# A change to a kernel

A Trainium2 kernel in Tile. Each change is traced through the code before it is run; then its result is given, and at the end why.

## The inputs

From the reference program:

~~~python
D_MODEL = 1024
BATCH = 1
SEQ = 256
DEPTH = 2
CTX_LEN = 256
GRID_W = 64
HEAD_DIM = 64
ROPE_BASE = 10000.0
BLOCK = 128
A_HEADS = 8
A_KV = 2
WINDOW = 128
B_HEADS = 8
B_KV = 2
LRU_WIDTH = D_MODEL
LRU_BLOCKS = 16
LRU_BLOCK_DIM = LRU_WIDTH // LRU_BLOCKS
CONV_W = 4
LRU_C = 8.0
D_FF = 4 * D_MODEL
N_BRANCH = 3
ALPHA = (2 * DEPTH) ** 0.25
BETA = (8 * DEPTH) ** -0.25
LN_EPS = 1e-5
RMS_EPS = 1e-6
NEG_INF = -1e30
IN_COLS = (A_HEADS + 2 * A_KV + B_HEADS + 2 * B_KV) * HEAD_DIM + 2 * LRU_WIDTH + N_BRANCH * D_MODEL
kernel_name = "hybrid_parallel_gated_dit_block"
_drawn_inputs = setup_inputs
def setup_inputs(seed: int = 0) -> dict:
    key = jax.random.key(seed)
    ks = jax.random.split(key, 32)
    f32 = jnp.float32
    L = DEPTH
    bd = LRU_BLOCK_DIM
    def nrm(k, shape, scale):
        return jax.random.normal(k, shape, f32) * scale
    u = jax.random.uniform(ks[17], (L, 2, LRU_WIDTH), f32, 0.9, 0.999)
    p = u ** (1.0 / LRU_C)
    c_lam = jnp.log(p) - jnp.log1p(-p)
    return {
        "x": nrm(ks[0], (BATCH, SEQ, D_MODEL), 1.0),
        "c": nrm(ks[1], (BATCH, D_MODEL), 1.0),
        "ctx": nrm(ks[2], (BATCH, CTX_LEN, D_MODEL), 1.0),
        "c_ctx": nrm(ks[3], (D_MODEL,), 1.0),
        "w_ada": nrm(ks[4], (L, D_MODEL, 6 * D_MODEL), D_MODEL ** -0.5),
        "b_ada": nrm(ks[5], (L, 6 * D_MODEL), 0.02),
        "w_in": nrm(ks[6], (L, D_MODEL, IN_COLS), D_MODEL ** -0.5),
        "a_sink": nrm(ks[7], (L, A_HEADS), 0.5),
        "b_q_gain": 1.0 + nrm(ks[8], (L, HEAD_DIM), 0.02),
        "b_k_gain": 1.0 + nrm(ks[9], (L, HEAD_DIM), 0.02),
        "c_conv_w": nrm(ks[10], (L, CONV_W, LRU_WIDTH), CONV_W ** -0.5),
        "c_conv_b": nrm(ks[11], (L, LRU_WIDTH), 0.02),
        "c_wr": nrm(ks[12], (L, 2, LRU_BLOCKS, bd, bd), bd ** -0.5),
        "c_br": nrm(ks[13], (L, 2, LRU_WIDTH), 0.02),
        "c_wi": nrm(ks[14], (L, 2, LRU_BLOCKS, bd, bd), bd ** -0.5),
        "c_bi": nrm(ks[15], (L, 2, LRU_WIDTH), 0.02),
        "c_lam": c_lam,
        "w_br_a": nrm(ks[18], (L, A_HEADS * HEAD_DIM, D_MODEL), BETA * (A_HEADS * HEAD_DIM) ** -0.5),
        "w_br_b": nrm(ks[19], (L, B_HEADS * HEAD_DIM, D_MODEL), BETA * (B_HEADS * HEAD_DIM) ** -0.5),
        "w_br_c": nrm(ks[20], (L, LRU_WIDTH, D_MODEL), BETA * LRU_WIDTH ** -0.5),
        "w_out": nrm(ks[21], (L, D_MODEL, D_MODEL), BETA * D_MODEL ** -0.5),
        "ln1_g": 1.0 + nrm(ks[22], (L, D_MODEL), 0.02),
        "ln1_b": nrm(ks[23], (L, D_MODEL), 0.02),
        "w_ff1": nrm(ks[24], (L, D_MODEL, D_FF), D_MODEL ** -0.5),
        "w_ff2": nrm(ks[25], (L, D_FF, D_MODEL), BETA * D_FF ** -0.5),
        "ln2_g": 1.0 + nrm(ks[26], (L, D_MODEL), 0.02),
        "ln2_b": nrm(ks[27], (L, D_MODEL), 0.02),
    }
def setup_inputs(seed=0):
    import zlib
    import numpy as np
    out = dict(_drawn_inputs(seed))
    spreads = {}
    factors = {'a_sink': 179.496,
     'b_q_gain': 30.032,
     'b_k_gain': 29.766,
     'c_conv_b': 3.864,
     'c_br': 51.4,
     'c_bi': 25.645}
    for name, (base, spread) in spreads.items():
        noise = np.random.default_rng([zlib.crc32(name.encode()), seed]).standard_normal(out[name].shape)
        drawn = base * np.exp(spread * noise) if base else spread * noise
        out[name] = __import__('jax').numpy.asarray(drawn.astype(out[name].dtype))
    for name, factor in factors.items():
        out[name] = (out[name] * factor).astype(out[name].dtype)
    return out
~~~

## The kernel

This version passes the check below. Parts that the changes do not touch are left out, as marked.

~~~python
from collections import deque
from contextlib import ExitStack
import concourse.bass as bass
import concourse.tile as tile
from concourse import mybir
from concourse._compat import with_exitstack
F32 = mybir.dt.float32
F32R = mybir.dt.float32r
AF = mybir.ActivationFunctionType
ALU = mybir.AluOpType
AX = mybir.AxisListType
D = 1024
KD = D // 128
SEQ = 256
T = 2 * SEQ
DEPTH = 2
HD = 64
FF = 4 * D
ALPHA = (2 * DEPTH) ** 0.25
LN_EPS = 1e-5
RMS_EPS = 1e-6
CTX, LAT = slice(0, SEQ), slice(SEQ, T)
BOTH = slice(0, T)
COL = dict(qA=0, kvA=512, qB=768, kvB=1280, xr=1536, yr=2560, g=3584)
VEC = {}
def _vec_layout():
    groups = [[("b_ada", 96)],
# ... lines 28 to 30 left out
    for gi, grp in enumerate(groups):
        r = 0
        for n, k in grp:
            VEC[n] = (gi, r, k, gi * 128 + r)
            r += k
    return groups
_VEC_GROUPS = _vec_layout()
class Kern:
    def __init__(self, tc, es, a):
        self.tc, self.nc, self.a = tc, tc.nc, a
        ec = es.enter_context
        self.pc = ec(tc.tile_pool(name="const", bufs=1))
        self.pl = ec(tc.tile_pool(name="layer", bufs=2))
# ... lines 44 to 49 stand in the diff
        self.pe = 0.0
        self.flags = set()
        self.bg = deque()
        self.bg_next = 0.0
        self.hi_act = True
    def g(self, name, dt=F32, shape=(128, T)):
        return self.pg.tile(list(shape), dt, tag="g", name=name)
    def ps(self, name):
        return self.pp.tile([128, 512], F32, tag="ps", name=name)
    def sm(self, name, n):
        return self.psm.tile([128, n], F32, tag="sm", name=name)
    def mm(self, out, lhsT, rhs, start, stop, cost=None, **kw):
        n = rhs.free_size()
        self.pe += cost if cost is not None else max(n * 0.42, 107)
        self.nc.tensor.matmul(out, lhsT, rhs, start=start, stop=stop, **kw)
    def tp(self, out, in_):
        if in_.dtype != F32:
            in_ = in_.bitcast(F32)
        self.pe += 107
        self.nc.tensor.transpose(out, in_, self.ident)
    def copy(self, eng, out, in_):
        if eng == "a":
            self.nc.scalar.copy(out, in_)
        elif eng == "v":
            self.nc.vector.tensor_copy(out, in_)
        else:
            self.nc.gpsimd.tensor_copy(out, in_)
    def split(self, hi, lo, src, eng="a"):
        self.copy(eng, hi, src)
        self.nc.vector.tensor_tensor(lo, src, hi.bitcast(F32), op=ALU.subtract)
# ... lines 80 to 82 left out
    def vr(self, name, i, n):
        c = VEC[name][3] + i
        return self.vt[:, c:c + n]
    def plan_units(self):
        a, U = self.a, []
        def cols(w, c0, r0=0, k=KD):
            return w[r0:r0 + 128 * k, c0:c0 + 256].rearrange("(k p) c -> p k c", p=128)
        for l in range(DEPTH):
            win = a["w_in"][l]
            order = [("xr", 0), ("xr", 1), ("yr", 0), ("yr", 1)] if l else [("xr", 0), ("yr", 0), ("xr", 1), ("yr", 1)]
            for n, b in order + [("xr", 2), ("yr", 2), ("xr", 3), ("yr", 3)]:
                U.append(((l, n, b), cols(win, COL[n] + 256 * b), KD))
            for n in ("kvA", "kvB"):
                U.append(((l, n), cols(win, COL[n]), KD))
            for n, gr in (("qA", 0), ("qA", 1), ("qB", 0), ("qB", 1)):
                U.append(((l, n, gr), cols(win, COL[n] + 256 * gr), KD))
            for j, br in enumerate("abc"):
# ... lines 100 to 105 stand in the diff
            f1 = lambda q: [((l, "f1", q, n), cols(a["w_ff1"][l], 1024 * q + 256 * n), KD) for n in range(4)]
            f2 = lambda q: [((l, "f2", q, n), cols(a["w_ff2"][l], 256 * n, 1024 * q), KD) for n in range(4)]
            U += f1(0) + f1(1) + f2(0) + f1(2) + f2(1) + f1(3) + f2(2) + f2(3)
        self.units = U
        self.u_dma = self.u_split = 0
        self.u_cur = -1
        self.raw, self.wt = {}, {}
        self.pieces = deque()
    def emit_dma(self, upto):
        while self.u_dma <= min(upto, len(self.units) - 1):
            i = self.u_dma
            _, src, k = self.units[i]
            raw = self.pr.tile([128, KD, 256], F32, tag="raw", name="raw")
            self.nc.sync.dma_start(out=raw[:, 0:k, :], in_=src)
            self.raw[i] = raw
            self.u_dma += 1
    def queue_split(self, i):
        if i >= len(self.units) or i < self.u_split:
            return
        assert i == self.u_split
        self.u_split += 1
        k = self.units[i][2]
        whi = self.pw.tile([128, KD, 256], F32R, tag="w", name="whi")
        wlo = self.pw.tile([128, KD, 256], F32R, tag="w", name="wlo")
        self.wt[i] = (whi, wlo)
        raw = self.raw.pop(i)
        for p in range(0, k, 2):
            def piece(p=p):
                self.split(whi[:, p:p + 2, :], wlo[:, p:p + 2, :], raw[:, p:p + 2, :],
                           "a" if self.hi_act else "v")
            self.pieces.append(piece)
    def flush_pieces(self):
        while self.pieces:
            self.pieces.popleft()()
    def take(self, key, prefetch=True):
# ... lines 141 to 153 stand in the diff
        self.ada_step()
        self.emit_dma(i + 2)
        self.queue_split(i + 1)
        self.emit_dma(i + 3 if not self.ada_q else i + 2)
        self.n_tick = 0
    def tick(self):
        self.n_tick += 1
        if self.pieces and self.n_tick % 3 == 1:
            self.pieces.popleft()()
        if self.bg and self.pe >= self.bg_next:
            self.bg_step()
    def bg_step(self):
        cost, f = self.bg.popleft()
        f()
        self.bg_next = self.pe + cost
# ... lines 169 to 199 stand in the diff
        pt = self.ps("ps_adaT")
# ... lines 201 to 247 stand in the diff
                    for s, src in ((0, a["c_ctx"]), (1, a["c"].rearrange("o d -> (o d)"))):
                        nc.scalar.dma_start(out=t[r + 8 * s:r + 8 * s + 8, :], in_=src.rearrange("(k p) -> k p", p=128))
                else:
                    src = a[n]
                    names = " ".join("abc"[:len(src.shape) - 1])
                    nc.scalar.dma_start(out=t[r:r + k, :],
                                        in_=src.rearrange(f"{names} (k p) -> ({names} k) p", p=128))
            vrow.append(t)
# ... lines 256 to 262 stand in the diff
            p = self.ps("ps_vec")
            nc.tensor.transpose(p[:, 0:n], t[0:n, :], self.ident[0:n, 0:n])
            nc.vector.tensor_copy(self.vt[:, 128 * gi:128 * gi + n], p[:, 0:n])
            if gi == 2:
                self.silu = pc.tile([128, KD, 32], F32, name="silu")
                nc.vector.memset(self.silu, 0.0)
                cc = self.vr("cc", 0, 16)
                sg = self.sm("sg", 16)
                nc.scalar.activation(sg, cc, AF.Sigmoid)
                nc.vector.tensor_tensor(self.silu[:, :, 0:2].rearrange("p k s -> p s k"),
                                        cc.rearrange("p (s k) -> p s k", s=2),
                                        sg.rearrange("p (s k) -> p s k", s=2), op=ALU.mult)
        self.x = []
        for k in range(KD):
            p = self.ps("ps_x")
            for t in range(4):
                self.tp(p[:, 128 * t:128 * t + 128], xin[t // 2][:, t % 2, 128 * k:128 * k + 128])
            xt = self.g("xT")
            self.copy("av"[k % 2], xt, p)
            self.x.append(xt)
        self.ones = pc.tile([128, 32], F32, name="ones")
        nc.vector.memset(self.ones, 1.0)
        self.comb = pc.tile([128, 128], F32, name="comb")
        nc.vector.memset(self.comb, 1.0 / (32 * D))
        self.eps_ln = pc.tile([128, 1], F32, name="eps_ln")
        nc.vector.memset(self.eps_ln, LN_EPS / ALPHA ** 2)
        self.eps_rms = pc.tile([128, 1], F32, name="eps_rms")
        nc.vector.memset(self.eps_rms, RMS_EPS)
        self.rc = pc.tile([128, 2, HD], F32, name="rc")
        self.rs = pc.tile([128, 2, HD], F32, name="rs")
        nc.scalar.dma_start(out=self.rc, in_=a["k_cos"])
        nc.scalar.dma_start(out=self.rs, in_=a["k_sin"])
        self.mask = pc.tile([128, 2, 128], F32, name="mask")
        nc.scalar.dma_start(out=self.mask, in_=a["k_mask"])
        self.gw = [[pc.tile([128, 4, 128], F32R, name=f"gw{i}{x}") for x in range(2)] for i in range(2)]
        zero = self.g("zero")
        nc.vector.memset(zero, 0.0)
        for t2 in self.gw:
            for t in t2:
                nc.gpsimd.tensor_copy(t, zero.rearrange("p (a b) -> p a b", a=4))
        lam = self.vr("c_lam", 0, 32)
# ... lines 304 to 308 left out
        self.sp = pc.tile([128, 32], F32, name="sp8")
        self.spn = pc.tile([128, 32], F32, name="sp8n")
        vv = nc.vector
        vv.tensor_scalar(ab, lam, -1.0, None, op0=ALU.mult)
        vv.tensor_tensor(ab, ab, lam, op=ALU.max)
        nc.scalar.activation(e, ab, AF.Exp, scale=-1.0)
        vv.tensor_scalar(s, e, 2.0, None, op0=ALU.add)
        vv.reciprocal(s, s)
        vv.tensor_tensor(y, e, s, op=ALU.mult)
        vv.tensor_tensor(y2, y, y, op=ALU.mult)
        vv.memset(s, 1.0 / 19)
        for n in range(17, 0, -2):
            vv.tensor_tensor(s, s, y2, op=ALU.mult)
            vv.tensor_scalar(s, s, 1.0 / n, None, op0=ALU.add)
        vv.tensor_tensor(s, s, y, op=ALU.mult)
        vv.tensor_scalar(ab, lam, -1.0, 0.0, op0=ALU.mult, op1=ALU.max)
        vv.scalar_tensor_tensor(s, s, 2.0, ab, op0=ALU.mult, op1=ALU.add)
        vv.tensor_scalar(self.sp, s, 8.0, None, op0=ALU.mult)
        vv.tensor_scalar(self.spn, s, -8.0, None, op0=ALU.mult)
        self.xd = self.pd.tile([KD, 128, T], F32, name="xd")
        self.ycd = self.pd.tile([KD, 128, T], F32, name="ycd")
    def layer_consts(self, l):
        nc, a = self.nc, self.a
        self.sink = self.pl.tile([128, 8], F32, tag="sink", name="sink")
        nc.sync.dma_start(out=self.sink, in_=a["a_sink"][l].partition_broadcast(128))
        self.nsink = self.pl.tile([128, 8], F32, tag="nsink", name="nsink")
        nc.vector.tensor_scalar(self.nsink, self.sink, -1.0, None, op0=ALU.mult)
        self.tab = {}
        for n in "qk":
            gt = self.pl.tile([128, HD], F32, tag="gain" + n, name="gain" + n)
            nc.sync.dma_start(out=gt, in_=a[f"b_{n}_gain"][l].partition_broadcast(128))
            tc_ = self.pl.tile([128, 2, HD], F32, tag="tabc" + n, name="tabc" + n)
            ts_ = self.pl.tile([128, 2, HD], F32, tag="tabs" + n, name="tabs" + n)
            gp = gt.rearrange("p (h r i) -> p h r i", h=2, r=2)
            for t in range(2):
                nc.gpsimd.tensor_tensor(tc_[:, t, :], self.rc[:, t, :], gt, op=ALU.mult)
                sv = self.rs[:, t, :].rearrange("p (h r i) -> p h r i", h=2, r=2)
                ov = ts_[:, t, :].rearrange("p (h r i) -> p h r i", h=2, r=2)
                for r in range(2):
                    nc.gpsimd.tensor_tensor(ov[:, :, r, :], sv[:, :, r, :], gp[:, :, 1 - r, :], op=ALU.mult)
            self.tab[n] = (tc_, ts_, gt)
    def cm(self, w, xs, cols, b, k=KD, name="ps_cm"):
        whi, wlo = w
        n = cols.stop - cols.start
        p = self.ps(name)
        o = p[:, 0:n]
        bs = slice(128 * b, 128 * b + 128)
        for i in range(k):
            xhi, xlo = xs[i]
            self.mm(o, whi[:, i, bs], xhi[:, cols], i == 0, False)
            self.mm(o, whi[:, i, bs], xlo[:, cols], False, False)
            self.mm(o, wlo[:, i, bs], xhi[:, cols], False, i == k - 1)
            self.tick()
            yield
        self.out = o
    def cm_now(self, *args, **kw):
# ... lines 365 to 386 stand in the diff
                                    in_=self.a[n][l, d, 2 * c:2 * c + 2].rearrange("b k e -> (b k) e"))
        hi, lo = self.gw[c % 2]
        for b in range(2):
            s = slice(64 * b, 64 * b + 64)
            nc.gpsimd.tensor_copy(hi[s, :, s], raw[s])
            nc.gpsimd.tensor_tensor(lo[s, :, s], raw[s], hi[s, :, s].bitcast(F32), op=ALU.subtract)
        return hi, lo
    def conv(self, l, c, p, cols):
# ... lines 395 to 399 left out
        r3 = p.rearrange("p (s t) -> p s t", t=SEQ)
        x3 = xc.rearrange("p (s t) -> p s t", t=SEQ)
        nc.scalar.activation(xc, p, AF.Identity, scale=w(1), bias=self.v("c_conv_b", 8 * l + c))
        for j, d in ((0, -1), (2, 1), (3, 2)):
            lo_, n = max(0, -d), SEQ - abs(d)
            o = x3[:, :, lo_:lo_ + n]
            nc.vector.scalar_tensor_tensor(o, r3[:, :, lo_ + d:lo_ + d + n], w(j), o, op0=ALU.mult, op1=ALU.add)
        self.split(hi, lo, xc, "v")
    def gates(self, l, c):
        nc = self.nc
        whi, wlo = self.lw.pop(c)
        xc, hi, lo = self.xc[c]
        for d in range(2):
            ps = []
            for j in range(2):
                p = self.ps("ps_gate")
                i = 2 * d + j
                self.mm(p, whi[:, i, :], hi, True, False)
                self.mm(p, whi[:, i, :], lo, False, False)
                self.mm(p, wlo[:, i, :], hi, False, True)
                ps.append(p)
            r, ig = self.g("lru_r"), self.g("lru_i")
            n = 16 * l + 8 * d + c
            nc.scalar.activation(r, ps[0], AF.Sigmoid, bias=self.v("c_br", n))
            nc.scalar.activation(ig, ps[1], AF.Sigmoid, bias=self.v("c_bi", n))
            self.lr[c, d] = (r, ig)
    LRU_PACE = 700
    def lru_rest(self, l, batch, cols):
        nc, bg = self.nc, self.bg
        st = {}
        cd = [(c, d) for c in batch for d in range(2)]
        n = lambda c, d: 16 * l + 8 * d + c
        for k in cd:
            def f(k=k):
                r, ig = self.lr.pop(k)
                th = self.g("lru_th")
                j = n(*k)
                nc.scalar.activation(th, r, AF.Tanh, scale=self.sp[:, j:j + 1])
                nc.gpsimd.tensor_tensor(ig, ig, self.xc[k[0]][0], op=ALU.mult)
                st[k] = [r, ig, th]
            bg.append((self.LRU_PACE, f))
        for k in cd:
            def f(k=k):
                r, ig, th = st[k]
                j = n(*k)
                nc.scalar.activation(r, r, AF.Exp, scale=self.spn[:, j:j + 1])
                q = self.g("lru_q")
                nc.gpsimd.tensor_tensor(q, r, r, op=ALU.mult)
                st[k].append(q)
            bg.append((self.LRU_PACE, f))
        for k in cd:
            def f(k=k):
                r, ig, th, q = st[k]
                nc.vector.scalar_tensor_tensor(q, q, 1.0, th, op0=ALU.add, op1=ALU.mult)
            bg.append((self.LRU_PACE, f))
        for k in cd:
            def f(k=k):
                r, ig, th, q = st[k]
                nc.scalar.activation(q, q, AF.Sqrt)
                nc.vector.tensor_tensor(ig, ig, q, op=ALU.mult)
            bg.append((self.LRU_PACE, f))
        for c in batch:
# ... lines 462 to 471 left out
            def f(c=c):
                hf, hb = st.pop((c, 0))[3], st.pop((c, 1))[3]
# ... lines 474 to 483 left out
        cols = BOTH if l == 0 else LAT
# ... lines 485 to 569 left out
        for st in zip(*lists):
# ... lines 571 to 581 left out
    def kstack(self, l, br, tb, x):
        nc = self.nc
        ks = self.g("kstk", F32R, (128, 2, 2, 2, HD))
# ... lines 585 to 589 left out
        self.ks[br, tb] = ks
        if all((br, t) in self.ks for t in range(4)):
# ... lines 592 to 600 left out
    def heads(self, l, br, tbs, nh, x_of, tabs, stack):
        xs, lists = {}, []
# ... lines 603 to 641 left out
        br, gr, tb = u
# ... lines 643 to 649 left out
    def s_step(self, u, j0, st):
        nc = self.nc
        br, gr, tb = u
        lat = tb >= 2
        nk, nb = (T, 2) if lat else (SEQ, 1)
        qt = self.qt[u]
        banks = [self.ps("ps_s") for _ in range(nb)]
        sc = [banks[0][:, 0:nk], banks[1][:, 0:nk] if lat else banks[0][:, nk:2 * nk]]
# ... lines 658 to 670 left out
        h0 = 4 * gr + j0
# ... lines 672 to 675 left out
        ps = []
# ... lines 677 to 698 left out
    def pv_step(self, u, kc, st, last):
        br, gr, tb = u
        if kc == 0:
            st["o"] = self.ps("ps_pv")
        t = st["pt"].pop(kc)
        for j in range(2):
            self.mm(st["o"][64 * j:64 * j + 64, 0:256], self.vv[br][:, kc, 64 * gr:64 * gr + 64], t[:, j::2, :],
                    kc == 0, last, cost=228)
        if last:
            for i in range(2):
                self.nc.vector.tensor_copy(self.y[br][2 * gr + i][:, 128 * tb:128 * tb + 128],
                                           st["o"][:, 128 * i:128 * i + 128])
    LAG_Q, LAG_S, LAG_T, PACE_S, PACE_T, DEPTH_U = 1600, 5500, 1300, 3000, 700, 3
    def attention(self, l):
        todo = deque((br, gr, tb) for br in "AB" for gr in range(2) for tb in ((2, 3, 0, 1) if l == 0 else (2, 3)))
# ... lines 714 to 716 left out
        while todo or live:
            now, soonest, step = self.pe, None, None
            for un in live:
                u, st = un["u"], un["st"]
                opts = []
                if un["pv"] < un["t"]:
                    opts.append((un["t_at"][un["pv"]] + self.LAG_T, "pv"))
                if un["s"] == 2 and un["t"] < un["n"]:
                    opts.append((max(un["s_at"] + self.LAG_S, t_next), "t"))
                if un["s"] < 2:
                    opts.append((max(un["q_at"] + self.LAG_Q, s_next), "s"))
                for at, what in opts:
                    if at <= now:
                        step = (un, what)
# ... lines 731 to 734 left out
            if step is None and todo and len(live) < self.DEPTH_U:
                u = todo[0]
                br, gr, tb = u
                if (l, "k", br) in self.flags and (l, "q") + u in self.flags:
# ... lines 739 to 742 left out
                    todo.popleft()
                    self.q_stage(u)
                    live.append(dict(u=u, st=dict(p=[], pt={}, kt=self.kt), s=0, t=0, pv=0, n=4 if tb >= 2 else 2,
                                     t_at=[], q_at=self.pe))
                    yield
                    continue
                if not live:
                    yield "need"
                    continue
            if step is None:
                if self.idle_filler:
                    self.pe = soonest
                else:
                    yield "wait"
                continue
            un, what = step
            u, st = un["u"], un["st"]
            if what == "pv":
                last = un["pv"] == un["n"] - 1
                self.pv_step(u, un["pv"], st, last)
                un["pv"] += 1
                if last:
                    live.remove(un)
                    left[u[0]] -= 1
                    if left[u[0]] == 0:
                        self.flags.add((l, "y", u[0]))
            elif what == "t":
                self.t_step(u, un["t"], st)
                un["t"] += 1
                un["t_at"].append(self.pe)
                t_next = self.pe + self.PACE_T
            else:
                self.s_step(u, 2 * un["s"], st)
                un["s"] += 1
                un["s_at"] = self.pe
                s_next = self.pe + (self.PACE_S if u[2] >= 2 else self.PACE_S / 2)
# ... lines 779 to 784 stand in the diff
        k = KD if br == "c" else KD // 2
        if br == "c":
            src = []
            for c in range(KD):
                t = self.g("yc")
                nc.sync.dma_start(out=t[:, cols], in_=self.ycd[c][:, cols])
                src.append(t)
        else:
            while (l, "y", br.upper()) not in self.flags:
                yield "need"
            src = self.y.pop(br.upper())
        ys = []
        for i in range(k):
            hi, lo = self.g("y_hi", F32R), self.g("y_lo", F32R)
# ... lines 799 to 823 stand in the diff
                    self.m[i] = (hi, lo)
    def residual(self, l, which, i, p, cols, x=None):
        nc = self.nc
# ... lines 827 to 833 stand in the diff
        for k in range(KD):
            j = k % 4
            self.mm(p[32 * j:32 * j + 32, 0:SEQ], self.ones, src[k], k < 4, k >= 4, cost=117, tile_position=(0, 32 * j))
        part = self.g(name)
        self.nc.scalar.copy(part[:, 0:SEQ], p[:, 0:SEQ])
        q = self.ps("ps_mean")
        self.mm(q[:, 0:SEQ], self.comb, part[:, 0:SEQ], True, True, cost=430)
        return q[:, 0:SEQ]
    def layernorm(self, l, which, s, final=False):
        nc = self.nc
        c = (CTX, LAT)[s]
        xs = [self.x[k][:, c] for k in range(KD)]
        mu = self.mean_rows(xs, "lnpart")
        sq = []
        for k in range(KD):
            nc.vector.tensor_tensor(xs[k], xs[k], mu, op=ALU.subtract)
            t = self.g("lnsq")
            nc.scalar.activation(t[:, 0:SEQ], xs[k], AF.Square)
            sq.append(t[:, 0:SEQ])
        var = self.mean_rows(sq, "lnpart")
        rstd = self.g("rstd")[:, 0:SEQ]
        nc.scalar.activation(rstd, var, AF.Sqrt, bias=self.eps_ln)
        nc.vector.reciprocal(rstd, rstd)
# ... lines 857 to 865 stand in the diff
                                    op0=ALU.mult, op1=ALU.add)
    def new_h(self):
        self.hn = [(self.g("h_hi", F32R), self.g("h_lo", F32R)) for _ in range(KD)]
    def tail_units(self, l, name, which, keys, xs, nxt=True):
        if l:
            for key in keys:
                w = self.take(key)
                for b in range(2):
                    p = self.cm_now(w, xs, LAT, b)
                    self.residual(l, which, 2 * key[-1] + b, p, LAT)
# ... lines 876 to 878 left out
        ws = [self.take(keys[0]), self.take(keys[1], prefetch=False)]
        for key, w in zip(keys, ws):
            for b in range(2):
                p = self.cm_now(w, xs, CTX, b)
                self.residual(l, which, 2 * key[-1] + b, p, CTX)
        self.new_h()
        self.layernorm(l, which, 0)
        for j, (key, w) in enumerate(zip(keys, ws)):
            if j:
                self.prefetch()
            for b in range(2):
                p = self.cm_now(w, xs, LAT, b)
                self.residual(l, which, 2 * key[-1] + b, p, LAT)
        self.h = self.hn
    def wout(self, l):
        cols = BOTH if l == 0 else LAT
        self.x = []
        for k in range(KD):
            t = self.g("xT")
            self.nc.sync.dma_start(out=t[:, cols], in_=self.xd[k][:, cols])
            self.x.append(t)
        for n in range(2):
            w = self.take((l, "wo", n))
# ... lines 902 to 905 left out
    def m_hl(self):
        return [self.m[i] for i in range(KD)]
# ... lines 908 to 914 left out
    def mlp(self, l):
        cols = BOTH if l == 0 else LAT
        f = {}
        def f1(q, ns=range(4)):
            for n in ns:
                w = self.take((l, "f1", q, n))
                for b in range(2):
# ... lines 922 to 924 left out
                    f.setdefault(q, []).append(t)
        def f2(q, ns=range(4)):
            for n in ns:
                w = self.take((l, "f2", q, n))
                for b in range(2):
                    self.residual(l, 2, 2 * n + b, self.cm_now(w, f[q], cols, b), cols)
        if l == 0:
            ws = [self.take((l, "f1", 0, 0)), self.take((l, "f1", 0, 1), prefetch=False)]
            f[0] = [(self.g("f_hi", F32R), self.g("f_lo", F32R)) for _ in range(4)]
            for c in (CTX, LAT):
                for j in range(2):
                    if c is LAT and j:
# ... lines 937 to 946 left out
        f.pop(0)
        f1(2)
        f2(1)
        f.pop(1)
        f1(3)
        f2(2)
        f.pop(2)
# ... lines 954 to 958 left out
    def pair(self, main, filler, ratio):
# ... lines 960 to 966 left out
        while True:
            if self.idle_filler or (tm * ratio <= tf and not hold):
# ... lines 969 to 972 left out
                if r is None:
                    continue
                if r == "need" and self.bg and self.idle_filler:
                    self.bg_step()
                    continue
# ... lines 978 to 985 left out
                self.idle_filler = True
            elif r == "need":
                r, d = run(main)
                if r == "end":
                    return
                if r == "need":
                    self.bg_step()
                elif r == "wait":
# ... lines 994 to 1005 stand in the diff
        for _ in self.kv(l, "A"):
            pass
        for _ in self.kv(l, "B"):
            pass
        for _ in self.q(l, "A", 0):
            pass
        def filler():
# ... lines 1013 to 1021 stand in the diff
            pass
        self.h = None
# ... lines 1024 to 1030 stand in the diff
@with_exitstack
def hybrid_block_kernel(es: ExitStack, tc: tile.TileContext, a: dict, out: bass.AP):
    nc = tc.nc
    K = Kern(tc, es, a)
    dbg = a.get("dbg", {})
    def dump(name, tiles):
        if name in dbg:
# ... lines 1038 to 1067 stand in the diff
_OUTS = [((1, SEQ, D), 'float32')]
def _constants():
    import numpy as np
    inv = np.float32(10000.0) ** (-np.arange(16, dtype=np.float32) / np.float32(16))
    t = np.arange(SEQ)
    cos = np.zeros((SEQ, HD), np.float32)
    sin = np.zeros((SEQ, HD), np.float32)
    for h, pos in ((0, t // 64), (1, t % 64)):
        ang = pos.astype(np.float32)[:, None] * inv[None, :].astype(np.float32)
# ... lines 1077 to 1086 left out
def kernel(**inputs):
# ... lines 1088 to 1090 left out
    from concourse import mybir as _mybir
    from concourse.bass_utils import run_bass_kernel_spmd as _run
    nc = _bacc.Bacc("TRN2", target_bir_lowering=False, num_devices=1)
    arrays, args = {}, {}
    data = {n: _np.ascontiguousarray(inputs[n]) for n in _INS}
    data.update(_constants())
    for name, v in data.items():
        arrays[f"in_{name}_dram"] = v
        args[name] = nc.dram_tensor(f"in_{name}_dram", v.shape, _mybir.dt.from_np(v.dtype), kind="ExternalInput").ap()
    (shape, dtype), = _OUTS
    out = nc.dram_tensor("out_0_dram", shape, _mybir.dt.from_np(_np.dtype(dtype)), kind="ExternalOutput").ap()
# ... lines 1102 to 1105 left out
~~~

## The check

Each version is built for the chip and then run in the instruction-level simulator with its race detector on. The run must end, and the outputs must be finite and agree with the reference within bounds. A version can fail by a data race, a semaphore race, a deadlock, NaN or inf, wrong values, a read of memory that it has not written, or a refusal by the build. The simulator fills memory that was never written with NaN and refuses most reads of bytes that still belong to an earlier tile. Tile gives a tile its slot at its first write; tiles of one tag take their slots in the order in which the code first writes them, while other ready work may be reordered; a deadlock over slots is found when the kernel is built. The race detector takes semaphore waits and drains, with what follows from them, as order. Queue order serves between TensorE's matmuls and transposes, except in the row-tile case below; on another engine it does not order a compute instruction's write after an earlier compute instruction's read, whatever the distance. It also counts as data races, when nothing orders them, two engines on one PSUM bank and 32-partition quadrant, reads included; two matmuls from different row tiles of one tiling mode into one bank and quadrant; and two Pool instructions in which different Q7 cores both read or both write the same 16 partitions, the cores being counted from each operand's start partition. A wait on an engine's compute instruction covers its earlier compute instructions. Most reads of SBUF or PSUM bytes last written under another tensor's name are refused, padding included.

## Change 1, to the kernel above

~~~diff
--- before.py
+++ after.py
@@ -44,6 +44,7 @@
         self.pg = ec(tc.tile_pool(name="gen", bufs=a.get("NG", 63)))
         self.pw = ec(tc.tile_pool(name="w", bufs=4))
         self.pr = ec(tc.tile_pool(name="raw", bufs=3))
+        self.pgw = ec(tc.tile_pool(name="gwraw", bufs=2))
         self.psm = ec(tc.tile_pool(name="small", bufs=24))
         self.pp = ec(tc.tile_pool(name="psum", bufs=8, space=bass.MemoryType.PSUM))
         self.pd = ec(tc.tile_pool(name="dram", bufs=1, space=bass.MemoryType.DRAM))
@@ -100,6 +101,7 @@
                 k = KD if br == "c" else KD // 2
                 for n in range(4):
                     U.append(((l, "g", br, n), cols(win, COL["g"] + 1024 * j + 256 * n), KD))
+                for n in range(4):
                     U.append(((l, "br", br, n), cols(a["w_br_" + br][l], 256 * n, 0, k), k))
             for n in range(4):
                 U.append(((l, "wo", n), cols(a["w_out"][l], 256 * n), KD))
@@ -141,13 +143,14 @@
         self.flush_pieces()
         i = self.u_cur = self.u_cur + 1
         assert self.units[i][0] == key, (self.units[i][0], key)
-        if i not in self.wt:
+        if i >= self.u_split:
             self.emit_dma(i)
             self.queue_split(i)
             self.flush_pieces()
         w = self.wt.pop(i)
         if prefetch:
             self.prefetch()
+        self.n_tick = 0
         return w
     def prefetch(self):
         i = self.u_cur
@@ -169,31 +172,40 @@
     def drain_bg(self):
         while self.bg:
             self.bg.popleft()[1]()
-    def ada_queue(self, l, grp):
-        st = {}
-        def dma(k):
-            raw = self.pr.tile([128, 2048], F32, tag="raw", name="raw_ada")
-            self.nc.sync.dma_start(out=raw, in_=self.a["w_ada"][l, 128 * k:128 * k + 128, 2048 * grp:2048 * grp + 2048])
-            st[k] = raw
-        def mms(k):
-            if k == 0:
+    def ada_queue(self, l, blocks):
+        nb, st = len(blocks), {}
+        ks = 4 // nb
+        def dma(i):
+            raw = self.pr.tile([128, ks, nb, 512], F32, tag="raw", name="raw_ada")
+            src = self.a["w_ada"][l, 128 * ks * i:128 * ks * (i + 1), :].rearrange("(k p) c -> p k c", p=128)
+            if nb == 4:
+                self.nc.sync.dma_start(out=raw[:, 0].rearrange("p b c -> p (b c)"),
+                                       in_=src[:, 0, 512 * blocks[0]:512 * blocks[0] + 2048])
+            else:
+                for j, b in enumerate(blocks):
+                    self.nc.sync.dma_start(out=raw[:, :, j, :], in_=src[:, :, 512 * b:512 * b + 512])
+            st[i] = raw
+        def mms(i):
+            if i == 0:
                 st["ps"] = self.ps("ps_ada")
-            raw = st.pop(k)
-            for j in range(4):
-                self.mm(st["ps"][32 * j:32 * j + 32, :], self.silu[:, k, :], raw[:, 512 * j:512 * j + 512],
-                        k == 0, k == KD - 1, cost=234, tile_position=(0, 32 * j))
-            if k == KD - 1:
-                self.ada_finish(l, grp, st["ps"])
-        for k in range(KD):
-            self.ada_q.append((lambda k=k: dma(k), lambda k=k: mms(k)))
+            raw = st.pop(i)
+            for k in range(ks):
+                kk = ks * i + k
+                for j in range(4):
+                    self.mm(st["ps"][32 * j:32 * j + 32, :], self.silu[:, kk, :], raw[:, k, j % nb, :],
+                            kk == 0, kk == KD - 1, tile_position=(0, 32 * j))
+            if ks * (i + 1) == KD:
+                self.ada_finish(l, blocks, st["ps"])
+        for i in range(KD // ks):
+            self.ada_q.append((lambda i=i: dma(i), lambda i=i: mms(i)))
     def ada_step(self):
         if self.ada_pend is not None:
             self.ada_pend()
             self.ada_pend = None
         if self.ada_q:
-            d, self.ada_pend = self.ada_q.popleft()
+            d, self.ada_pend = self.ada_q.pop(0)
             d()
-    def ada_finish(self, l, grp, ps):
+    def ada_finish(self, l, blocks, ps):
         nc = self.nc
         rows = self.g("ada_rows")
         nc.vector.tensor_copy(rows, ps)
@@ -201,47 +213,49 @@
         for i in range(4):
             self.tp(pt[:, 128 * i:128 * i + 128], rows[:, 128 * i:128 * i + 128])
         if l not in self.mod:
-            self.mod[l] = self.pl.tile([128, 48, 2], F32, tag="mod", name="mod")
-        m = self.mod[l][:, 16 * grp:16 * grp + 16, :]
+            self.mod[l] = {}
         src = pt.rearrange("p (i j r) -> p j i r", i=4, j=4)
-        for s in range(2):
-            nc.vector.tensor_tensor(
-                m[:, :, s].rearrange("p (j i) -> p j i", i=4), src[:, :, :, s],
-                self.vr("b_ada", 48 * l + 16 * grp, 16).rearrange("p (j i) -> p j i", i=4), op=ALU.add)
-        def mv(c):
-            return self.mod[l][:, 8 * c:8 * c + 8, :]
-        def new(name):
-            return self.pl.tile([128, KD, 2], F32, tag=name, name=name)
-        def ln_affine(which, lsrc, sc, sh):
-            gs, bs = new(f"gs{which}"), new(f"bs{which}")
+        for j, b in enumerate(blocks):
+            m = self.pl.tile([128, 4, 2], F32, tag=f"mod{b}", name=f"mod{b}")
             for s in range(2):
-                nc.vector.tensor_tensor(gs[:, :, s], self.vr(f"ln{which}_g", 8 * lsrc, 8), sc[:, :, s], op=ALU.mult)
-                nc.vector.tensor_tensor(bs[:, :, s], self.vr(f"ln{which}_b", 8 * lsrc, 8), sc[:, :, s], op=ALU.mult)
-            nc.vector.tensor_tensor(bs, bs, sh, op=ALU.add)
-            return gs, bs
-        if grp == 0:
-            sc = self.sc1 = new("sc1")
-            nc.vector.tensor_scalar(sc, mv(1), 1.0, None, op0=ALU.add)
-            if l > 0:
-                self.aff[l - 1, 2] = ln_affine(2, l - 1, sc, mv(0))
-        elif grp == 1:
-            g = self.gf[l, 1] = new("gf1")
-            nc.vector.tensor_scalar(g, mv(2), 0.5 / ALPHA, None, op0=ALU.mult)
-        else:
-            sc = new("sc2")
-            nc.vector.tensor_scalar(sc, mv(4), 1.0, None, op0=ALU.add)
-            self.aff[l, 1] = ln_affine(1, l, sc, mv(3))
-            g = self.gf[l, 2] = new("gf2")
-            nc.vector.tensor_scalar(g, mv(5), 1.0 / ALPHA, None, op0=ALU.mult)
+                nc.vector.tensor_tensor(m[:, :, s], src[:, j, :, s], self.vr("b_ada", 48 * l + 4 * b, 4), op=ALU.add)
+            self.mod[l][b] = m
+        def new(name, which, hf):
+            key = (name, l, which)
+            if key not in self.der:
+                self.der[key] = {}
+            t = self.pl.tile([128, 4, 2], F32, tag=f"{name}{which}{hf}", name=f"{name}{which}{hf}")
+            self.der[key][hf] = t
+            return t
+        for b in blocks:
+            what, hf = b // 2, b % 2
+            if what in (1, 4):
+                which = 0 if what == 1 else 1
+                sc, sh = self.mod[l][b], self.mod[l][b - 2]
+                g, bb = new("gs", which, hf), new("bs", which, hf)
+                nc.vector.tensor_scalar(g, sc, 1.0, None, op0=ALU.add)
+                if which == 0 and l == 0:
+                    nc.vector.tensor_copy(bb, sh)
+                    continue
+                ll, ln = (l - 1, 2) if which == 0 else (l, 1)
+                for s in range(2):
+                    nc.vector.tensor_tensor(bb[:, :, s], self.vr(f"ln{ln}_b", 8 * ll + 4 * hf, 4), g[:, :, s], op=ALU.mult)
+                    nc.vector.tensor_tensor(g[:, :, s], self.vr(f"ln{ln}_g", 8 * ll + 4 * hf, 4), g[:, :, s], op=ALU.mult)
+                nc.vector.tensor_tensor(bb, bb, sh, op=ALU.add)
+            elif what in (2, 5):
+                t = new("gf", 1 if what == 2 else 2, hf)
+                nc.vector.tensor_scalar(t, self.mod[l][b], (0.5 if what == 2 else 1.0) / ALPHA, None, op0=ALU.mult)
+    def dv(self, name, l, which, k, s):
+        return self.der[name, l, which][k // 4][:, k % 4, s:s + 1]
     def setup(self):
         nc, a, pc = self.nc, self.a, self.pc
-        self.ada_q, self.ada_pend = deque(), None
-        self.mod, self.aff, self.gf = {}, {}, {}
+        self.ada_q, self.ada_pend = [], None
+        self.mod, self.der = {}, {}
         self.ident = pc.tile([128, 128], F32, name="ident")
         nc.scalar.dma_start(out=self.ident, in_=a["k_ident"])
         vrow = []
         for gi, grp in enumerate(_VEC_GROUPS):
-            t = pc.tile([128, 128], F32, name=f"vrow{gi}")
+            t = self.g("vrow", shape=(128, 128))
             for n, k in grp:
                 r = VEC[n][1]
                 if n == "cc":
@@ -256,7 +270,6 @@
         xin = [self.pw.tile([128, 2, D], F32, tag="w", name="xin") for _ in range(2)]
         for s, src in ((0, a["ctx"]), (1, a["x"])):
             nc.scalar.dma_start(out=xin[s], in_=src[0].rearrange("(t p) d -> p t d", p=128))
-        self.ada_queue(0, 0)
         self.vt = pc.tile([128, 3 * 128], F32, name="vt")
         for gi, t in ((2, vrow[2]), (0, vrow[0]), (1, vrow[1])):
             n = sum(k for _, k in _VEC_GROUPS[gi])
@@ -365,22 +378,20 @@
         for _ in self.cm(*args, **kw):
             pass
         return self.out
-    def first_h(self):
-        nc = self.nc
-        self.h = []
-        for k in range(KD):
+    def first_h(self, ks):
+        nc = self.nc
+        for k in ks:
             h = self.g("hf")
             for s, c in ((0, CTX), (1, LAT)):
                 nc.scalar.activation(h[:, c], self.x[k][:, c], AF.Identity,
-                                     scale=self.sc1[:, k, s:s + 1], bias=self.mod[0][:, k, s:s + 1])
+                                     scale=self.dv("gs", 0, 0, k, s), bias=self.dv("bs", 0, 0, k, s))
             hi, lo = self.g("h_hi", F32R), self.g("h_lo", F32R)
             self.split(hi, lo, h, "v")
             self.h.append((hi, lo))
             nc.sync.dma_start(out=self.xd[k], in_=self.x[k])
-        self.x = None
     def lru_weights(self, l, c):
         nc = self.nc
-        raw = self.g("gw_raw", shape=(128, 4, 64))
+        raw = self.pgw.tile([128, 4, 64], F32, tag="gw", name="gw_raw")
         for d in range(2):
             for j, n in enumerate(("c_wr", "c_wi")):
                 nc.sync.dma_start(out=raw[:, 2 * d + j, :],
@@ -779,6 +790,16 @@
                 if un["s"] == 2:
                     self.qt.pop(u)
             yield
+    def merge_gates(self, l, br):
+        cols = BOTH if l == 0 else LAT
+        self.tg = []
+        for n in range(4):
+            w = self.take((l, "g", br, n))
+            for b in range(2):
+                yield from self.cm(w, self.h, cols, b)
+                t = self.g("tg")
+                self.nc.scalar.activation(t[:, cols], self.out, AF.Tanh, scale=0.5)
+                self.tg.append(t)
     def merge_branch(self, l, br, first, last):
         nc = self.nc
         cols = BOTH if l == 0 else LAT
@@ -799,25 +820,17 @@
             self.split(hi[:, cols], lo[:, cols], src[i][:, cols], "a")
             ys.append((hi, lo))
         for n in range(4):
-            tg = []
-            w = self.take((l, "g", br, n))
-            for b in range(2):
-                yield from self.cm(w, self.h, cols, b)
-                t = self.g("tg")
-                nc.scalar.activation(t[:, cols], self.out, AF.Tanh, scale=0.5)
-                tg.append(t)
             w = self.take((l, "br", br, n))
             for b in range(2):
                 yield from self.cm(w, ys, cols, b, k)
                 i = 2 * n + b
+                t = self.tg[i][:, cols]
+                nc.vector.scalar_tensor_tensor(t, t, 1.0, self.out, op0=ALU.add, op1=ALU.mult)
                 if first:
-                    m = self.g("m")
-                    nc.vector.scalar_tensor_tensor(m[:, cols], tg[b][:, cols], 1.0, self.out, op0=ALU.add, op1=ALU.mult)
-                    self.m[i] = m
+                    self.m[i] = self.tg[i]
                     continue
-                t, m = tg[b], self.m[i]
-                nc.vector.scalar_tensor_tensor(t[:, cols], t[:, cols], 1.0, self.out, op0=ALU.add, op1=ALU.mult)
-                nc.vector.tensor_tensor(m[:, cols], m[:, cols], t[:, cols], op=ALU.add)
+                m = self.m[i]
+                nc.vector.tensor_tensor(m[:, cols], m[:, cols], t, op=ALU.add)
                 if last:
                     hi, lo = self.g("m_hi", F32R), self.g("m_lo", F32R)
                     self.split(hi[:, cols], lo[:, cols], m[:, cols], "a")
@@ -827,7 +840,7 @@
         for s, c in ((0, CTX), (1, LAT)):
             if c.start >= cols.start and c.stop <= cols.stop:
                 o = p[:, c.start - cols.start:c.stop - cols.start]
-                nc.vector.scalar_tensor_tensor(self.x[i][:, c], o, self.gf[l, which][:, i, s:s + 1], self.x[i][:, c],
+                nc.vector.scalar_tensor_tensor(self.x[i][:, c], o, self.dv("gf", l, which, i, s), self.x[i][:, c],
                                                op0=ALU.mult, op1=ALU.add)
     def mean_rows(self, src, name):
         p = self.ps("ps_sum")
@@ -857,9 +870,9 @@
         for k in range(KD):
             nc.vector.tensor_tensor(xs[k], xs[k], rstd, op=ALU.mult)
             if not final:
-                gs, bs = self.aff[l, which]
+                nxt = (l, 1) if which == 1 else (l + 1, 0)
                 h = self.g("hf")[:, 0:SEQ]
-                nc.scalar.activation(h, xs[k], AF.Identity, scale=gs[:, k, s:s + 1], bias=bs[:, k, s:s + 1])
+                nc.scalar.activation(h, xs[k], AF.Identity, scale=self.dv("gs", *nxt, k, s), bias=self.dv("bs", *nxt, k, s))
                 hi, lo = self.hn[k]
                 self.split(hi[:, c], lo[:, c], h, "v")
             nc.gpsimd.tensor_scalar(xs[k], xs[k], self.v(f"ln{which}_g", 8 * l + k), self.v(f"ln{which}_b", 8 * l + k),
@@ -994,12 +1007,8 @@
                     self.pe += 200
     def layer(self, l):
         a = self.a
-        if l == 0:
-            for grp in (1, 2):
-                self.ada_queue(0, grp)
-        else:
-            for grp in (1, 2):
-                self.ada_queue(1, grp)
+        for g in ((4, 5, 6, 7), (8, 9, 10, 11)):
+            self.ada_queue(l, g)
         self.layer_consts(l)
         self.lru(l)
         self.ks, self.qs, self.qt, self.vv, self.y, self.m = {}, {}, {}, {}, {}, {}
@@ -1013,9 +1022,9 @@
             yield from self.q(l, "A", 1)
             yield from self.q(l, "B", 0)
             yield from self.q(l, "B", 1)
-            yield from self.merge_branch(l, "a", True, False)
-            yield from self.merge_branch(l, "b", False, False)
-            yield from self.merge_branch(l, "c", False, True)
+            for br in "abc":
+                yield from self.merge_gates(l, br)
+                yield from self.merge_branch(l, br, br == "a", br == "c")
         fl = filler()
         self.pair(self.attention(l), fl, a.get("RATIO", 1.2))
         for _ in fl:
@@ -1024,7 +1033,7 @@
         self.wout(l)
         if l == 0:
             self.layernorm(l, 1, 1)
-            self.ada_queue(1, 0)
+            self.ada_queue(1, (0, 1, 2, 3))
         else:
             self.layernorm(l, 1, 1)
         self.mlp(l)
@@ -1038,30 +1047,35 @@
             for i, t in enumerate(tiles):
                 nc.sync.dma_start(out=dbg[name][i], in_=t if t.dtype == F32 else t.bitcast(F32))
     K.dump = dump
-    if True:
-        K.plan_units()
-        K.setup()
+    K.plan_units()
+    K.setup()
+    K.h = []
+    for hf in range(2):
+        K.ada_queue(0, (hf, 2 + hf))
         while K.ada_q or K.ada_pend:
             K.ada_step()
-            K.emit_dma(0) if not K.ada_q else None
-        K.first_h()
-        dump("h0", [t[0] for t in K.h])
-        K.layer(0)
-        K.layernorm(0, 2, 1)
-        for k in range(KD):
-            nc.sync.dma_start(out=K.xd[k], in_=K.x[k])
-        dump("x1", K.x)
-        K.x = None
-        K.layer(1)
-        K.layernorm(1, 2, 1, final=True)
-        for t in range(2):
-            o = K.pw.tile([128, D], F32, tag="w", name="o")
-            for hf in range(2):
-                p = K.ps("ps_o")
-                for k in range(4):
-                    K.tp(p[:, 128 * k:128 * k + 128], K.x[4 * hf + k][:, SEQ + 128 * t:SEQ + 128 * t + 128])
-                K.copy("av"[hf], o[:, 512 * hf:512 * hf + 512], p)
-            nc.sync.dma_start(out=out[0, 128 * t:128 * t + 128, :], in_=o)
+        if hf == 0:
+            K.emit_dma(1)
+            for i in range(2):
+                K.queue_split(i)
+            K.flush_pieces()
+        K.first_h(range(4 * hf, 4 * hf + 4))
+    K.x = None
+    K.layer(0)
+    K.layernorm(0, 2, 1)
+    for k in range(KD):
+        nc.sync.dma_start(out=K.xd[k], in_=K.x[k])
+    K.x = None
+    K.layer(1)
+    K.layernorm(1, 2, 1, final=True)
+    for t in range(2):
+        o = K.pw.tile([128, D], F32, tag="w", name="o")
+        for hf in range(2):
+            p = K.ps("ps_o")
+            for k in range(4):
+                K.tp(p[:, 128 * k:128 * k + 128], K.x[4 * hf + k][:, SEQ + 128 * t:SEQ + 128 * t + 128])
+            K.copy("av"[hf], o[:, 512 * hf:512 * hf + 512], p)
+        nc.sync.dma_start(out=out[0, 128 * t:128 * t + 128, :], in_=o)
 _INS = ['x', 'c', 'ctx', 'c_ctx', 'w_ada', 'b_ada', 'w_in', 'a_sink', 'b_q_gain', 'b_k_gain', 'c_conv_w', 'c_conv_b',
         'c_wr', 'c_br', 'c_wi', 'c_bi', 'c_lam', 'w_br_a', 'w_br_b', 'w_br_c', 'w_out', 'ln1_g', 'ln1_b',
         'w_ff1', 'w_ff2', 'ln2_g', 'ln2_b']
~~~

### Trace

**1. The diff, hunk by hunk.**
- Pools: new `gwraw`, bufs=2, for `gw_raw`.
- `plan_units`: per branch, four `g` units and then four `br` units.
- `take`: tests `i >= self.u_split`; resets `n_tick`.
- `ada_queue`: takes lists of 512-column blocks, raw tile `[128, ks, nb, 512]`, tag `raw`.
- `ada_finish`: tags `mod{b}`, `gs/bs/gf{which}{hf}` and dictionary `der`.
- `setup`: `vrow` moves to tag `g`; the first `ada_queue` call moves out.
- `first_h(ks)`: half of the rows at a time.
- `lru_weights`: new pool.
- `merge_gates` is new; `merge_branch` uses `self.tg`.
- `residual` and `layernorm` read `dv`.
- `layer` and main: new call order, early split of units 0 and 1.

**2. SBUF bytes per partition.** gen 63 x 2048 = 129024. w 4 x 8192 = 32768. raw 3 x 8192 = 24576. gwraw 2 x 1024 = 2048. small 24 x 128 = 3072, if the widest is 32 columns. Const: ident 512, vt 1536, silu 1024, ones 128, comb 512, two eps padded to 64, rc and rs 1024, mask 1024, gw 8192, sp and spn 256: 14272. Layer: sinks 64, gains 512, tabc 1024, tabs 1024, mod 12 x 32 = 384, gs/bs/gf 12 x 32 = 384: 3392, twice 6784. Sum 212544. The Trainium skill's SBUF page leaves 224 minus 16 KiB, of which about 212,800 bytes can be used. So about 300 bytes remain. The same sum before the change is 212288: 1536 of `vrow` and 256 of layer tiles leave, 2048 arrive. A small tile 32 bytes wider would have cost 768, over the old margin of about 550, so 128 is an upper bound. Only an unseen constant between about 300 and about 550 bytes would break it.

**3. The ada DMA.** `(0, 2)`: nb=2, ks=2, four trips. Trip 0 reads rows 0..255 and trip 3 rows 768..1023. `src[:, :, 512*b:...]` is [128,2,512], like `raw[:, :, j, :]`. With nb=4, ks=1, `src[:, 0, 2048:4096]` for blocks 4..7 is [128,2048], and so is the rearranged `raw[:, 0]`. Every raw element is written before its matmul.

**4. The ada matmuls.** `kk = ks*i + k` runs 0..7. Start is at kk 0, stop at 7. With nb=2 the column tiles j=0..3 take blocks 0,1,0,1, so all four quadrants are written and `tensor_copy(rows, ps)` reads nothing stale. Each start clears only its own quadrant's bits, as the skill's PSUM page states, so four groups in one bank do not disturb each other. All use full K=128, so no two row tiles meet.

**5. `ada_finish` indices.** `src[p, j, i, r]` is row 32j+r, column 128i+p. Block b takes `b_ada` at 48l+4b, four columns, which is the old 16*grp + 4j + i. Is the shift ready when the scale is reached? `mod[l][b-2]`: (0,2) gives 0; (1,3) gives 1; (4..7) contains no scale; (8..11) needs 6 and 7, written in the preceding group. In the s loop `bb` reads g = 1+scale before `g` is multiplied by the gain. That equals the old affine. Layer 0 uses g and a copy of the shift. Gate factors 0.5/ALPHA and 1/ALPHA are kept.

**6. Tags with bufs=2.** Each of the 24 tags is created once per layer, so twice in all. No slot is recycled.

**7. Are `der` entries present when read?** `first_h` reads half hf after that half's queue is emptied, pending step included. Layer 0 needs 17 `ada_step` calls before `wout`; each prefetching take makes one and over forty units precede. Norm 2 of layer 0 reads `(1, 0)`; nine steps are needed and the MLP has 32 units. `nxt` gives (l,1) or (l+1,0), and the final norm skips it.

**8. Early split.** Raw slots for units 0 and 1 follow released ada tiles. `whi0, wlo0, whi1, wlo1` fill four w slots, two after the transposes that read `xin`. `take(0)`: 0 < 2, pop; `queue_split(1)` returns since 1 < 2. `take(1)`: pop; `queue_split(2)` meets `i == self.u_split`. From there the state is the former one. For other i, "not in `wt`" and `i >= u_split` coincide, since a unit is popped only once.

**9. Raw slots in steady state.** The order is ada0, u2, ada1, u3. The fourth needs ada0, whose matmuls were issued in `ada_step` before u3's DMA. No cycle.

**10. `vrow` and `gw_raw`.** The three `vrow` tiles are live together; the transposes read `t[0:n, :]`, rows filled by DMA. `gw_raw` is wholly written by four [128,64] DMAs and read by the Pool copies; two slots rotate by release.

**11. Merge order.** The takes are g 0..3, br 0..3 per branch, matching the plan. `self.out` is set at the end of `cm`, with no yield before Tanh or the multiply reads it. `self.m[i] = self.tg[i]` survives because `merge_gates` rebinds `self.tg` to a new list. Sum and scale are unchanged. All accesses use `cols`, so layer 1 reads no unwritten half. The multiply has one PSUM input.

**12. Does the gen pool overflow?** Gates a now run before `(l, "y", "A")` is set, so 8 `tg` tiles coexist with attention A, where formerly there were none. Once A is finished, merge a holds 8 ys and 8 `tg` (16), against 8 + 2 + 8 = 18 formerly; afterwards 8 m and 8 `tg`. Branch c: h 16, m 8, tg 8, yc 8, ys 16 make 56 of 63; in the last loop the tiles total 48. During attention A the rest (q stacks, K, V, probabilities, recurrence leftovers) lies in lines left out, so the total cannot be formed. B's unread q stacks plus A's y plus 8 `tg` is about 20, near the former peak of later phases. Moving `gw_raw` out also frees slots.

**13. `ycd` before its read.** The background recurrence writes it. All three gate groups now precede the `yc` loads, so the loads come later in `pe` than before, not earlier.

**14. Weighing.** No printed line yields a race, unwritten read or wrong index. The residual risks are gen slots during attention A (deadlock at build) and the SBUF margin of about 300 bytes. The riskiest new access is the in-place write of `self.tg[i]` that becomes `m`; the fresh `self.tg = []` closes it. The forecast is a pass.

Verdict before the run: it passes the check (chance of passing: 77 in 100).

### Result

The version passed the check.

## Why change 1 passed

A near version read memory that it had not written, or went out of bounds:

~~~text
RuntimeError: Attempt to read data for sbuf tensor h_hi_8416 (id: 998) accessed memory that's potentially conflicting with
  - h_lo_5629 (line 57, id: 738)
~~~

From that version to this one:

~~~diff
--- before.py
+++ after.py
@@ -1062,6 +1062,10 @@
         K.first_h(range(4 * hf, 4 * hf + 4))
     K.x = None
-    for l in range(DEPTH):
-        K.layer(l)
+    K.layer(0)
+    K.layernorm(0, 2, 1)
+    for k in range(KD):
+        nc.sync.dma_start(out=K.xd[k], in_=K.x[k])
+    K.x = None
+    K.layer(1)
     K.layernorm(1, 2, 1, final=True)
     for t in range(2):
~~~

`tail_units` for layer 0 ends with `self.new_h()`, `self.layernorm(l, which, 0)` and `self.h = self.hn`. Argument 0 selects `CTX`, so only the context columns of each new `h_hi`/`h_lo` are written. The last `tail_units` call of `mlp` is left out, but it is likely the one that makes layer 1's `h`. The `LAT` half depends on the main program: `K.layernorm(0, 2, 1)`, where `split(hi[:, c], lo[:, c], h, "v")` fills the latent columns of the same tiles. Change 1 re-indents this call and keeps it between `K.layer(0)` and `K.layer(1)`.

The near version looped over `K.layer(l)` without it. Its message names a read of `h_hi_8416` that conflicts with `h_lo_5629`, an older tile whose bytes were not overwritten. The reading instruction is not named; likely it is a layer 1 projection on `xhi[:, cols]`. The rule comes from the checker: most reads of bytes last written under another tensor's name are refused. On a chip such a read would return stale values (not run).

The near version also lacked `nc.sync.dma_start(out=K.xd[k], in_=K.x[k])`. Layer 1's `wout` would then reload the old `xd` and lose layer 0's residual result. That would be a second fault behind the first (not run); the passing version has neither.

The trace in hindsight. The forecast was right, resting on steps 3 to 11, which close the new indices, dictionaries and unit order. The handover of `h` and `xd` between layers, where the near version broke, was never traced.

Step 7 is false in "over forty units precede": 8 + 2 + 4 + 24 = 38 come before `wout`, still enough for 17 steps.

Step 12 is false in "make 56 of 63" and "total 48". The last printed reader of `h` is `merge_gates` for c, before the `yc` loads. That leaves 8 + 8 + 8 + 16 = 40, and about 32 in the last loop with `m_hi`/`m_lo` counted.

Step 12's attention total and step 13's `ycd` writer rest on left-out lines. The pass settles the build's space and slot doubts.

To carry over. When a change rewrites the code between two layers, check for each tile handed over which call writes each column half, and that every DRAM copy the next layer reloads is still stored.
